# A change to a kernel

A Trainium2 kernel in raw Bass. Each change is traced through the code before it is run; then its result is given, and at the end why.

## The inputs

From the reference program:

~~~python
D_MODEL = 2048
BATCH = 1
SEQ = 256
DEPTH = 1
GRID_W = 64
D_ATTN = D_MODEL // 2
HEAD_DIM = 128
N_ATTN_HEADS = D_ATTN // HEAD_DIM
WIN_R = 8
WIN_C = 16
D_REC = D_MODEL - D_ATTN
REC_BLOCKS = 8
REC_BLOCK_W = D_REC // REC_BLOCKS
CONV_W = 4
C_RG = 8.0
D_IN_PROJ = 3 * D_ATTN + 2 * D_REC
D_FF = -(-8 * D_MODEL // (3 * 256)) * 256
D_PLE = 256
EPS = 1e-6
NEG_INF = -1e9
A_HEADS = D_MODEL // (2 * HEAD_DIM)
A_WIDTH = A_HEADS * HEAD_DIM
DILATED_PAIRS = ((128, 1), (512, 4), (2048, 16))
BLK = 128
ROPE_THETA = 500000.0
A_ROT_DIM = HEAD_DIM // 4
B_HEADS = D_MODEL // (2 * HEAD_DIM)
MLA_Q_RANK = D_MODEL // 4
MLA_KV_RANK = D_MODEL // 4
MLA_NOPE = 128
MLA_ROPE = 64
MLA_V = 128
B_WIDTH = B_HEADS * MLA_V
MIX_WIDTH = A_WIDTH + B_WIDTH
IN_SPLITS = [A_WIDTH, 2 * A_WIDTH, 3 * A_WIDTH, 3 * A_WIDTH + MLA_Q_RANK,
             3 * A_WIDTH + MLA_Q_RANK + MLA_KV_RANK]
IN_COLS = 3 * A_WIDTH + MLA_Q_RANK + MLA_KV_RANK + MLA_ROPE
PEER_HEADS = 8
PEER_N_KEYS = 128
def setup_inputs(seed=0):
    out = dict(first_inputs(seed))
    for name, value in second_inputs(seed + 1).items():
        if name != "x":
            out[name + "_2"] = value
    return out
def setup_inputs(seed=0):
    import zlib
    import numpy as np
    out = dict(_drawn_inputs(seed))
    spreads = {}
    factors = {'b_rg_a': 8.0, 'b_rg_i': 6.383, 'g_ple_pre': 3.607}
    for name, (base, spread) in spreads.items():
        noise = np.random.default_rng([zlib.crc32(name.encode()), seed]).standard_normal(out[name].shape)
        drawn = base * np.exp(spread * noise) if base else spread * noise
        out[name] = __import__('jax').numpy.asarray(drawn.astype(out[name].dtype))
    for name, factor in factors.items():
        out[name] = (out[name] * factor).astype(out[name].dtype)
    return out
~~~

## The kernel

This version passes the check below. Parts that the changes do not touch are left out, as marked.

~~~python
from contextlib import ExitStack, contextmanager
import numpy as np
import concourse.bass as bass
from concourse import mybir
ALU = mybir.AluOpType
ACT = mybir.ActivationFunctionType
AXX = mybir.AxisListType.X
F32 = mybir.dt.float32
F32R = mybir.dt.float32r
I32 = mybir.dt.int32
U32 = mybir.dt.uint32
P = 128
S = 256
T = S // P
D = 2048
KD = D // P
# ... lines 17 to 19 left out
GRID_W, ROWS = 64, S // 64
WIN_R, WIN_C = 8, 16
# ... lines 22 to 24 left out
KF = FF // P
# ... lines 26 to 28 left out
LAT = 512
# ... lines 30 to 33 left out
NEXP = NKEY * NKEY
NEB = NEXP // P
RAW = 4
PARTS = 4
WOVEN = 48
# ... lines 39 to 41 left out
BAND = 512
CH = 2048
SLOTS = 8
DOWN = KF
HID_Q = KF // 4
ADA_W = 512
ADA_G = 6 * D // ADA_W
ADA_EARLY = 1
ADA_DOWN = ADA_EARLY + KF // 4
ADA_FFN = ADA_DOWN + 7
ADA_U = ADA_FFN + 1
ADA_U_FIRST = WOVEN
ADA_U_STEPS = (ADA_G - ADA_U) * KD
DOWN_ADA = (ADA_FFN - ADA_DOWN) * KD
def down_ada(m):
    return range(max(m - 3, 0) * DOWN_ADA // (DOWN - 3), max(m - 2, 0) * DOWN_ADA // (DOWN - 3))
def down_ada_loads(m):
    def at(i):
        return max(0, 3 + -(-(2 * i - 6) * (DOWN - 3) // DOWN_ADA))
    return [i for i in range(2, DOWN_ADA // 2) if at(i) == m]
def down_ada_ends(g):
    return next(m for m in range(DOWN) if (g - ADA_DOWN + 1) * KD <= down_ada(m).stop)
ADA_SLOTS = 8
# ... lines 65 to 72 left out
N_IN = 40
# ... lines 74 to 91 left out
def build_program(nc, io):
    PLAN, N_CHUNKS = stream_plan()
    with ExitStack() as ctx:
        place = {}
        def sb(name, shape, dt=F32):
            place[name] = -(-nc.sbuf_base // 32) * 32
            return ctx.enter_context(nc.sbuf_tensor(name, shape, dt))
        def rounded(name, over, first, words):
            return nc.alloc_sbuf_tensor_at(name, [P, words], F32R, offset=place[over] + 4 * first)
        sems = {}
        def sem(name):
            if name not in sems:
                sems[name] = ctx.enter_context(nc.semaphore(name))
            return sems[name]
        ring = sb("ring", [P, SLOTS * CH])
        resid = sb("resid", [P, T, D])
        nat = sb("nat", [P, T, D])
        xT = sb("xT", [P, KD, S])
        aux = sb("aux", [P, 2, D])
        big = sb("big", [P, KF * S])
        misc = sb("misc", [P, 7168])
        cols = sb("cols", [P, NCOLS])
        ident = sb("ident", [P, P])
        ones = sb("ones", [P, P])
        rope_t = sb("rope_t", [P, T, 2 * (ROT_A + ROT_B)])
        pT = sb("pT", [P, 2, S])
        conv_tmp = sb("conv_tmp", [P, 2, S])
        modc = sb("modc", [P, 2, KD])
        ssq = sb("ssq", [P, T, 4])
        st = sb("st", [P, 32])
        stats = sb("stats", [P, T, 4, 6])
        mv = sb("mv", [P, T, 2])
        sp = sb("sp", [P, 4, 2 * RB])
        mxs = sb("mxs", [P, 2, 2 * T])
        den = sb("den", [P, 2, 2 * T])
# ... lines 127 to 148 left out
        bias1 = misc[:, 0:NH * 6 * GRID_W].rearrange("p (h r c) -> p h r c", h=NH, r=6)
        rg_w = misc[:, 3072:3072 + 32 * P].rearrange("p (z g b c) -> p z g b c", z=2, g=2, b=RB)
        scratch1 = misc[:, 3072:5120]
# ... lines 152 to 157 stand in the diff
        dot_sum = misc[:, 6656:7168].rearrange("p (b s) -> p b s", b=2)
        rotT = misc[:, 4096:4096 + 9 * S].rearrange("p (h s) -> p h s", h=9)
        rope_scr = misc[:, 4096:4096 + 4 * 288]
        scratch2 = misc[:, 4096:4096 + 1536]
        scratch3 = misc[:, 0:1536]
        heads_sq = misc[:, 6656:7168].rearrange("p (b s) -> p b s", b=2)
        subk = misc[:, 6400:6656].rearrange("p (a k) -> p a k", a=2)
        qb = misc[:, 0:2 * S].rearrange("p (b s) -> p b s", b=2)
# ... lines 166 to 186 left out
        ada_acc_u = auxf[:, 0:ADA_W]
        mod_rows_u = auxf[:, ADA_W:ADA_W + D]
        def beside(name, over, lo_over, lo_first):
            gap = (place[lo_over] - place[over]) // 4 + lo_first
            both = rounded(name, over, 0, gap + KD * S)
            hi = both[:, 0:KD * S].rearrange("p (k s) -> p k s", k=KD)
            lo = both[:, gap:gap + KD * S].rearrange("p (k s) -> p k s", k=KD)
            def pair(k):
                at = both[:, k * S:(k + 1) * S]
# ... lines 196 to 234 left out
        weight_dram = nc.dram_tensor("weight_dram", [P, NEB * S], F32).ap()
        ple_dram = nc.dram_tensor("ple_dram", [P, T * D], F32).ap()
        gelu_dram = nc.dram_tensor("gelu_dram", [P, NEB * S], F32).ap()
        mod_dram = nc.dram_tensor("mod_dram", [6, D], F32).ap()
        ada_loaded = [sem(f"ada_loaded{i}") for i in range(ADA_SLOTS // 2)]
        multiplied = sem("multiplied")
        taken = sem("taken")
        for n in ("x_in", "cols_in", "consts_in", "bias_in", "rg_in", "bias_masked", "dve_step", "act_step",
# ... lines 243 to 249 stand in the diff
                  "score_out", "out_ready", "out_done", "sk_in", "mixed_out", "iota_done",
                  "topk_exp_in", "topk_exp_out", "modc_ready", "softplus_in", "softplus_exp",
# ... lines 252 to 268 left out
        def wait_multiplied(eng, phase, j, it=0, per=0):
# ... lines 270 to 276 left out
        def ada_bank(g):
            return bank[0 if isinstance(g, int) and ADA_DOWN - 1 <= g < ADA_DOWN + 3 else 4]
        def wait_bank(pe, phase, o, it=0, per=0):
# ... lines 280 to 282 left out
        def loop(eng, n):
            return eng.Fori(0, n)
        class Steps:
# ... lines 286 to 297 left out
            def loop(self, n, per):
                with self.eng.Fori(0, n) as it:
                    start, self.off = self.n, it * per
                    yield it
                    assert self.n == start + per, (self.n - start, per)
                self.off = 0
                self.n = start + n * per
# ... lines 305 to 412 left out
        class PacedDVE:
# ... lines 414 to 418 left out
            def biased(self, h):
# ... lines 420 to 434 left out
                v.tensor_scalar(mxs[:, h % 2, T:2 * T], mxs[:, h % 2, 0:T], -1.0, None, ALU.mult).then_inc(
# ... lines 436 to 448 left out
            def low(self, h):
                v, kind, steps, g = self.v, self.kind, self.steps, self.off + h
                v.wait_ge(sem(f"{kind}_sq"), g + 1)
                if self.sums:
                    sq, total, done = self.sums
                    if h:
                        i = v.tensor_tensor(total, sq(0) if h == 1 else total, sq(h), ALU.add)
                        if h == NH - 1:
                            i.then_inc(done, 1)
                        else:
                            steps.link(i)
                v.scalar_tensor_tensor(out=self.lo[:, h, :], in0=bank[7][:, 0:S],
                                       scalar=self.gain_of(h), in1=self.hi[:, h, :].bitcast(F32), op0=ALU.mult,
                                       op1=ALU.subtract).then_inc(sem(f"{kind}_lo"), 1)
        class PacedACT:
# ... lines 464 to 483 left out
            def out(self, h):
# ... lines 485 to 487 left out
                a.activation(self.hi[:, h, :], ps, ACT.Copy, scale=self.gain_of(h)).then_inc(sem(f"{kind}_hi"), 1)
# ... lines 489 to 492 left out
        def split_turn_hi(a, name, n, hi, scale):
            for k in range(n):
                a.wait_ge(sem("x_turned"), TURN_AT[name] + k + 1)
                a.activation(hi[:, k, :], bank[4 + k % 4][:, 0:S], ACT.Copy, scale=scale(k)).then_inc(
# ... lines 497 to 508 left out
        def mod_lo(v, steps, name, k, hi, lo):
# ... lines 510 to 515 left out
            v.tensor_tensor(lo[:, k, :], pT[:, k % 2, :], hi[:, k, :].bitcast(F32), ALU.subtract).then_inc(
                sem("x_lo_out"), 1)
        def split_turn_lo(v, name, n, hi, lo, scale):
            for k in range(n):
                v.wait_ge(sem("x_hi_out"), TURN_AT[name] + k + 1)
                v.scalar_tensor_tensor(out=lo[:, k, :], in0=bank[4 + k % 4][:, 0:S], scalar=scale(k),
                                       in1=hi[:, k, :].bitcast(F32), op0=ALU.mult, op1=ALU.subtract).then_inc(
# ... lines 523 to 525 left out
        def _(sp_):
# ... lines 527 to 530 left out
            def ada_load(j, g, ada_to=ada_ring):
                s = 2 * j % ADA_SLOTS
                sp_.wait_ge(sem("ada_used"), KD * g + 2 * j + 2)
# ... lines 534 to 548 left out
            sp_.wait_ge(sem("ada_used"), ADA_SLOTS)
# ... lines 550 to 617 left out
            sp_.wait_ge(sem("mod_ready"), ADA_G)
# ... lines 619 to 628 left out
        def _(pe):
            pe.wait_ge(sem("pT_in"), 16)
            def pproj_panel(c):
# ... lines 632 to 634 left out
                for t in range(T):
                    for k in range(2):
                        at = (c % 2) * 2 * BAND + k * BAND
# ... lines 638 to 647 left out
            pe.wait_ge(sem("ones_set"), 1)
# ... lines 649 to 705 left out
            def wout_chunk(n, halves=range(T), between=None):
# ... lines 707 to 712 left out
                hi, lo = ((heads1_hi, heads1_lo), (rec1_hi, rec1_lo))[part]
                return moving_chunk(n, lambda t: wout_bank(2 * (i // 2) + t), of_half(hi, 4 * q),
                                    of_half(lo, 4 * q), q == 0, q == 1, halves, between)
            def mean(part):
                pe.wait_ge(sem("heads_summed"), part + 1)
                for t in range(T):
# ... lines 719 to 728 stand in the diff
            pe.wait_ge(sem("at1_lo"), NH)
            for n in range(N_IN + 1, N_IN + 13):
                if n == N_IN + 8:
                    pe.wait_ge(sem("rec_lo_out"), RB)
                wout_chunk(n).then_inc(multiplied, 1)
                if n in (N_IN + 2, N_IN + 5):
                    mean((n - N_IN) // 5)
            for n in range(N_IN + 13, N_IN + 16):
# ... lines 737 to 778 left out
            pe.wait_ge(sem("mod_ready"), ADA_DOWN - 1)
            def down_chunk(m, halves=range(T), between=None):
                half, q, c = m // (2 * HID_Q), m // 2 % HID_Q, 2 * (m // (2 * HID_Q)) + m % 2
                high_first = m == DOWN - 1 and 0 in halves
                if 0 in halves:
                    pe.wait_ge(sem("hi_ready" if high_first else "lo_ready"), SPLIT_DOWN + m + 1)
                    pe.wait_ge(sem("hid_ready"), half * HID_Q + q + 1)
                    if q == 0 and half:
                        pe.wait_ge(sem("mod_ready"), ADA_DOWN + 3)
# ... lines 788 to 802 left out
            def down_sums(m):
                if m == 2:
# ... lines 805 to 811 stand in the diff
            for m in range(DOWN - 3):
                down_chunk(m, between=lambda: down_sums(m)).then_inc(multiplied, 1)
            for m in range(DOWN - 3, DOWN):
                i = down_chunk(m, (0,))
                if m >= DOWN - 2:
                    i.then_inc(sem("down_half"), 1)
            for m in range(DOWN - 3, DOWN):
# ... lines 819 to 822 left out
            pe.wait_ge(sem("mod_ready"), ADA_FFN)
# ... lines 824 to 845 left out
                                    each=(lambda k: n4_next(4 * q + k)) if c == 0 else None)
            for k in range(4):
# ... lines 848 to 856 stand in the diff
            pe.wait_ge(sem("hn_ready"), 3)
            pe.wait_ge(sem("mod_ready"), ADA_U)
# ... lines 859 to 1108 left out
            with loop(pe, WOVEN // PARTS - 1) as it:
                for j in range(PARTS):
                    dots_of_block(j + PARTS, it)
            dots_of_block(ADA_U_FIRST, 0)
            for g in range(ADA_U, ADA_G):
                first = ADA_U_FIRST + 1 + (g - ADA_U) * KD
                with loop(pe, KD // PARTS) as it:
# ... lines 1116 to 1122 stand in the diff
            pe.wait_ge(sem("mod_ready"), ADA_G)
            def values_of_block(j, it, start=False, stop=False):
                pe.wait_ge(sem("lo_ready"), SPLIT_EXP + NEB + j + 1 + PARTS * it)
                if j % 2 == 0:
                    pe.wait_ge(sem("coef_ready"), j // 2 + 1 + PARTS // 2 * it)
                for t in reversed(range(T)):
                    if start and t == 0:
                        pe.wait_ge(sem("gelu_done"), NEB)
# ... lines 1131 to 1142 left out
            for t in range(T):
                for j in range(NEB - PARTS, NEB):
                    if t == 0:
                        pe.wait_ge(sem("lo_ready"), SPLIT_EXP + NEB + j + 1)
# ... lines 1147 to 1157 left out
        def _(a):
# ... lines 1159 to 1163 left out
            a.wait_ge(sem("ones_set"), 1)
# ... lines 1165 to 1170 left out
            def copy_out(phase, o, dst, it=0, per_chunks=0, chunk=0, func=ACT.Copy, width=BAND, signal=True):
# ... lines 1172 to 1175 left out
                return i
            def upper_in(n):
                a.wait_ge(raw_loaded[n % RAW], 16 * (n // RAW + 1))
# ... lines 1179 to 1184 stand in the diff
                    .then_inc(sem("ple_copied"), 1)
            a.wait_ge(sem("x_in"), 16 * T)
            a.activation(resid[:, 1, :], nat[:, 1, :], ACT.Square, accum_out=st[:, 1:2]).then_inc(sem("x_normed"), 1)
# ... lines 1188 to 1191 left out
            a.activation(nat[:, 1, :], nat[:, 1, :], ACT.Copy, scale=st[:, 17:18]).then_inc(sem("x_normed"), 1)
# ... lines 1193 to 1195 left out
            for k in range(KD):
                a.wait_ge(sem("x_turned"), TURN_AT["n1"] + k + 1)
                a.activation(x1_hi[:, k, :], bank[4 + k % 4][:, 0:S], ACT.Copy, scale=x_gain(k)).then_inc(
# ... lines 1199 to 1285 left out
            a.wait_ge(multiplied, N_IN)
# ... lines 1287 to 1295 left out
            def heads_out(c):
                for t in range(T):
                    wait_multiplied(a, "wout", 2 * c + 1)
                    a.activation(mixed1[:, t, c * BAND:(c + 1) * BAND], wout_bank(2 * c + t)[:, :], ACT.Copy,
                                 scale=st[:, 20 + t:21 + t]).then_inc(taken, 1)
            for i in range(4, 13):
                if i == 4:
                    heads_out(0)
                if i in (4, 6, 8):
                    heads_out(i // 2 - 1)
# ... lines 1306 to 1311 stand in the diff
                             accum_out=ssq[:, t, c:c + 1]).then_inc(sem("mixed_sq"), 1)
                a.wait_ge(sem("mixed_sq"), n + 1)
# ... lines 1314 to 1325 left out
            for t in range(T):
# ... lines 1327 to 1332 left out
                a.activation(nat[:, t, 1024:2048], resid[:, t, 1024:2048], ACT.Copy, scale=st[:, 16 + t:17 + t]).then_inc(
# ... lines 1334 to 1337 left out
            def ffn_upper(j, it=0):
                a.wait_ge(raw_loaded[j % RAW], 16 * ((SPLIT_GU + j) // RAW + 1) + 32 * it)
                wait_multiplied(a, "gateup", j - PARTS, it, 8)
                a.activation(ffn_hi[j % PARTS], ffn_raw[j % RAW], ACT.Copy).then_inc(sem("hi_ready"), 1)
            def gated(it, uppers):
                for j in range(4):
# ... lines 1344 to 1347 left out
                    for c in (2 * j, 2 * j + 1):
                        if c < uppers:
# ... lines 1350 to 1355 stand in the diff
                a.activation(ffn_hi[m % PARTS], ffn_raw[m % RAW], ACT.Copy).then_inc(sem("hi_ready"), 1)
            def hidden_hi(n):
# ... lines 1358 to 1360 left out
                a.activation(hid_part(n)[:, 0], hid_raw[n % HID_Q], ACT.Copy).then_inc(sem("hid_hi"), 1)
# ... lines 1362 to 1366 left out
            def down_out(o):
                wait_multiplied(a, "down", 2 * HID_Q * (o // 4) + 2 * HID_Q - 2 + o // 2 % 2)
                a.activation(nat[:, o % 2, o // 2 * BAND:(o // 2 + 1) * BAND], down_bank(o)[:, :], ACT.Copy)
# ... lines 1370 to 1372 left out
            for m in range(4, DOWN):
                if m % 2 == 0 and 2 <= m // 2 < 2 * HID_Q:
                    hidden_hi(m // 2)
# ... lines 1376 to 1381 stand in the diff
                a.activation(ffn_hi[j % PARTS], ffn_raw[j % RAW], ACT.Copy).then_inc(sem("hi_ready"), 1)
            def down_squares(t):
                for c in (2, 3):
                    if t == 0:
                        a.wait_ge(sem("down_half"), c - 1)
                    else:
                        wait_multiplied(a, "down", DOWN - 4 + c)
# ... lines 1389 to 1398 left out
            def n4_upper(k):
                a.wait_ge(sem("x_turned"), TURN_AT["n4"] + k + 1)
                a.activation(n4_hi[:, k, :], bank[4 + k % 4][:, 0:S], ACT.Copy, scale=n4_gain(k)).then_inc(
# ... lines 1402 to 1427 left out
            for j in range(4, 16):
                if j % 4 == 3:
                    if j == 7:
                        a.wait_ge(sem("root_taken"), 4)
                    for t in range(T):
# ... lines 1433 to 1438 stand in the diff
                             bias=st[:, 26 + t:27 + t]).then_inc(sem("hn_ready"), 1)
            def x_uppers(q):
# ... lines 1441 to 1445 left out
            a.activation(idle[:, 0:1], ones[:, 0:1], ACT.Sigmoid)
# ... lines 1447 to 1470 left out
            def lat_upper(k):
                a.wait_ge(sem("x_turned"), TURN_AT["n6"] + k + 1)
                a.activation(lat_hi[:, k, :], bank[4 + k % 4][:, 0:S], ACT.Copy, scale=lat_gain(k)).then_inc(
                    sem("x_hi_out"), 1)
            def heads_turned(chunk):
                turned, _, ta = turn_sems("tq")
                for e in range(*TURN_CHUNK[chunk]):
                    if e % 2:
                        a.wait_ge(turned, e + 1)
                        a.activation(natT[:, e - 1, :], bank[4 + e % 4][:, 0:S], ACT.Copy).then_inc(ta, 1)
# ... lines 1481 to 1484 left out
            def pair_out(i, o, half):
                for s in range(2):
                    at = (4 * (i % 2) + 2 * s) * S
                    wait_multiplied(a, "mla", i - UQR_AT)
                    a.activation(aux[:, half, at:at + 2 * S], out_bank("mla", o + s)[:, :], ACT.Copy).then_inc(taken, 1)
# ... lines 1490 to 1496 left out
            for i in range(4, P2_N - 3):
                at, s_ = (at2, i - 30) if i < 41 else (at3, i - 42)
# ... lines 1499 to 1570 left out
            def query(j, it):
# ... lines 1572 to 1574 left out
                a.activation(qb[:, j % 2, :], out_bank("pq", j)[:, 0:S], ACT.Copy).then_inc(taken, 1)
            def score_copy(j, it):
                a.wait_ge(sem("scores"), it * 8 + j + 1)
                a.activation(score[:, it * 8 + j, :], bank[4 + j % 2][:, 0:S], ACT.Copy).then_inc(sem("score_out"), 1)
# ... lines 1579 to 1587 left out
            def upper(j, it=0, first=False):
                a.wait_ge(raw_loaded[j % RAW], 16 * (SPLIT_EXP // RAW + j // RAW + 1) + 16 * it)
                if not first:
                    a.wait_ge(sem("expert_used"), j - PARTS + 1 + PARTS * it)
                a.activation(part_hi[j % PARTS], raw[j % RAW], ACT.Copy).then_inc(
                    sem("hi_ready"), 1)
            def gelu(j, it=0, first=False):
                a.wait_ge(sem("dots_summed"), j + 1 + PARTS * it)
                if j % 2 == 0 and not first:
                    a.wait_ge(gelu_stored[j // 2 % 2], 16 * (j // 4) + 16 * it)
                a.activation(gelu_out[:, j // 2 % 2, (j % 2) * S:(j % 2 + 1) * S],
                             dot_sum[:, j % 2, :], ACT.Gelu).then_inc(sem("gelu_done"), 1)
                if j % 2:
                    a.wait_ge(sem("gelu_done"), j + 1 + PARTS * it)
                    if isinstance(it, int):
                        a.dma_start(gelu_dram[:, (j - 1) * S:(j + 1) * S], gelu_out[:, j // 2 % 2, :]).then_inc(
                            gelu_stored[j // 2 % 2], 16)
                    else:
                        a.dma_start(gelu_dram[:, bass.ds(((j - 1) + PARTS * it) * S, 2 * S)],
                                    gelu_out[:, j // 2 % 2, :]).then_inc(gelu_stored[j // 2 % 2], 16)
            for j in range(WOVEN):
                upper(PARTS + j)
# ... lines 1610 to 1620 stand in the diff
                    a.wait_ge(sem("expert_used"), NEB + 2 * q - 2 + PARTS * it)
                a.activation(coef_hi[:, q % 2, :], weight_in[:, q % 2, :], ACT.Copy).then_inc(sem("coef_hi_ready"), 1)
            for j in range(PARTS):
                upper(NEB + j)
                gelu(NEB - PARTS + j)
# ... lines 1626 to 1642 left out
        def _(v):
# ... lines 1644 to 1646 left out
            def roots(count, eps, n=2, src=0, dst=16, parts=None):
                rms_n[0] += 1
                v.tensor_scalar(st[:, src:src + n], st[:, src:src + n], 1.0 / count, eps, ALU.mult, ALU.add)\
                    .then_inc(sem("rms_in"), 1)
                v.wait_ge(sem("root_out"), rms_n[0])
                got = st[:, 2:4] if n == 2 else st[:, 8:12]
                link(v.reciprocal(st[:, dst:dst + n], got))
            v.memset(ones[:, :], 1.0).then_inc(sem("ones_set"), 1)
            mark(v.memset(xrT[:, :, 0:2], 0.0))
            v.memset(xrT[:, :, 2 + S:XP], 0.0).then_inc(sem("xr_padded"), 1)
            v.wait_ge(sem("cols_in"), 16)
            lam = cols[:, COLS["lam"]:COLS["lam"] + 2 * RB]
            link(v.tensor_scalar(sp[:, 0, :], lam, -1.0, None, ALU.mult))
            v.tensor_tensor(sp[:, 0, :], sp[:, 0, :], lam, ALU.max).then_inc(sem("softplus_in"), 1)
# ... lines 1661 to 1673 left out
            v.memset(mxs[:, 0, 0:1], 0.0).then_inc(sem("root_taken"), 1)
# ... lines 1675 to 1682 left out
            def lower_in(n, part=None):
                v.wait_ge(sem("hi_ready"), n + 1)
                cs = slice(0, CH) if part is None else slice(part * CH // 2, (part + 1) * CH // 2)
                i = v.tensor_tensor(raw_lo[n % RAW][:, cs], ffn_raw[n % RAW][:, cs], ffn_hi[n % PARTS][:, cs].bitcast(F32),
                                    ALU.subtract)
                if part == 0:
                    mark(i)
                else:
                    i.then_inc(sem("lo_ready"), 1)
# ... lines 1692 to 1694 left out
            for k in range(KD):
                v.wait_ge(sem("x_hi_out"), TURN_AT["n1"] + k + 1)
                v.scalar_tensor_tensor(out=x1_lo[:, k, :], in0=bank[4 + k % 4][:, 0:S], scalar=x_gain(k),
                                       in1=x1_hi[:, k, :].bitcast(F32), op0=ALU.mult, op1=ALU.subtract).then_inc(
# ... lines 1699 to 1741 left out
            def bias_1(h, t):
                at = 2 - 2 * t
# ... lines 1744 to 1785 left out
            v.memset(mxs[:, 0, 0:1], 0.0).then_inc(sem("ada_used"), ADA_SLOTS)
            v.wait_ge(sem("ada_used"), ADA_SLOTS)
            v.memset(mxs[:, 0, 0:1], 0.0).then_inc(sem("ada_rowsum"), 1)
# ... lines 1789 to 1806 left out
            for b in range(RB):
# ... lines 1808 to 1810 left out
                v.scalar_tensor_tensor(out=rec1_lo[:, b, :], in0=recH[:, b * S:(b + 1) * S], scalar=gain("g_rec_out")(b),
                                       in1=rec1_hi[:, b, :].bitcast(F32), op0=ALU.mult, op1=ALU.subtract).then_inc(
                    sem("rec_lo_out"), 1)
            lower_in(N_IN + 6)
            v.tensor_reduce(conv_tmp[:, 1, :], rec1_sq.rearrange("p k s -> p s k"), AXX, ALU.add).then_inc(
                sem("heads_summed"), 1)
            lower_in(N_IN + 7)
            v.wait_ge(sem("cact_ready"), 1)
            def ada(k, g, ring_=ada_ring, acc=ada_acc):
# ... lines 1820 to 1835 stand in the diff
                v.tensor_tensor(mod_row[0:1, :], ada_bank(g)[0:1, 0:ADA_W], mod_row[0:1, :], ALU.add).then_inc(
                    sem("mod_ready"), 1)
            def some_ada(first):
                for k in range(first, first + 4):
                    ada(k % KD, k // KD)
            def mixed_in(n, t, c):
# ... lines 1842 to 1851 left out
                v.memset(mxs[:, 0, 0:1], 0.0).then_inc(sem("mixed_piece"), 1)
# ... lines 1853 to 1861 left out
            lower_in(N_IN + 8)
            mean_roots(1)
            v.memset(conv_tmp[:, :, :], 0.0).then_inc(sem("zeros_set"), 1)
            lower_in(N_IN + 9)
            some_ada(4)
            lower_in(N_IN + 10)
# ... lines 1868 to 1875 stand in the diff
            lower_in(N_IN + 13)
            lower_in(N_IN + 14)
            mixed_in(2, 0, 1)
            mixed_in(3, 1, 1)
            lower_in(N_IN + 15)
            for t in range(T):
# ... lines 1882 to 1896 left out
                v.memset(mxs[:, 0, 0:1], 0.0).then_inc(sem("root_taken"), 1)
# ... lines 1898 to 1933 left out
            def down_lower(m):
                v.wait_ge(sem("hi_ready"), SPLIT_DOWN + m + 1)
                v.tensor_tensor(raw_lo[m % RAW], ffn_raw[m % RAW], ffn_hi[m % PARTS].bitcast(F32), ALU.subtract)\
                    .then_inc(sem("lo_ready"), 1)
            def hidden_lo(n):
                v.wait_ge(sem("hid_hi"), n + 1)
                v.tensor_tensor(hid_part(n)[:, 1], hid_raw[n % HID_Q], hid_part(n)[:, 0].bitcast(F32),
                                ALU.subtract).then_inc(sem("hid_ready"), 1)
# ... lines 1942 to 1947 left out
            for m in range(3, DOWN):
                if m % 2 == 0 and 2 <= m // 2 < 2 * HID_Q:
                    hidden_lo(m // 2)
                if 2 * HID_Q + 6 <= m < 2 * HID_Q + 10:
# ... lines 1952 to 1954 left out
                    v.wait_ge(sem("row_in"), 16 * (T + 3))
                    mark(v.tensor_tensor(nat[:, o % 2, cs], nat[:, o % 2, cs], aux[:, 1, cs], ALU.mult))
# ... lines 1957 to 1971 stand in the diff
                v.tensor_tensor(raw_lo[j % RAW], ffn_raw[j % RAW], ffn_hi[j % PARTS].bitcast(F32), ALU.subtract)\
                    .then_inc(sem("lo_ready"), 1)
# ... lines 1974 to 1980 left out
            def down_taken(t, c):
                cs = slice(c * BAND, (c + 1) * BAND)
                v.wait_ge(sem("down_sq"), 2 * t + c - 1)
                v.tensor_tensor(nat[:, t, cs], down_bank(2 * c + t)[:, :], aux[:, 1, cs], ALU.mult).then_inc(taken, 1)
# ... lines 1985 to 1995 left out
            def n4_lower(k):
                v.wait_ge(sem("x_hi_out"), TURN_AT["n4"] + k + 1)
                v.scalar_tensor_tensor(out=n4_lo[:, k, :], in0=bank[4 + k % 4][:, 0:S], scalar=n4_gain(k),
                                       in1=n4_hi[:, k, :].bitcast(F32), op0=ALU.mult, op1=ALU.subtract).then_inc(
# ... lines 2000 to 2020 left out
            v.memset(mxs[:, 0, 0:1], 0.0).then_inc(sem("root_taken"), 1)
# ... lines 2022 to 2031 left out
            for j in range(4, 16):
# ... lines 2033 to 2039 left out
                    v.wait_ge(sem("modc_in"), 32)
                    v.tensor_scalar(modc[:, 0, :], modc[:, 0, :], 1.0, None, ALU.add).then_inc(sem("modc_ready"), 1)
# ... lines 2042 to 2048 stand in the diff
            def gated_sum(t):
                gated_piece(3, t)
# ... lines 2051 to 2059 left out
            def normed(t):
                link(v.tensor_scalar(st[:, 26 + t:27 + t], mv[:, t, 0:1], st[:, 16 + t:17 + t], -1.0, ALU.mult, ALU.mult))
                v.memset(mxs[:, 0, 0:1], 0.0).then_inc(sem("root_taken"), 1)
# ... lines 2063 to 2072 left out
            v.tensor_scalar(nat[:, 1, 0:D // 2], resid[:, 1, 0:D // 2], mv[:, 1, 0:1], st[:, 17:18],
                            ALU.subtract, ALU.mult).then_inc(sem("hn_ready"), 1)
# ... lines 2075 to 2095 left out
            def lat_norm(c):
# ... lines 2097 to 2103 left out
                for t in range(T):
                    at = lat[:, t, c * LAT:(c + 1) * LAT]
# ... lines 2106 to 2112 left out
            def lat_lower(k):
                v.wait_ge(sem("x_hi_out"), TURN_AT["n6"] + k + 1)
                v.scalar_tensor_tensor(out=lat_lo[:, k, :], in0=bank[4 + k % 4][:, 0:S], scalar=lat_gain(k),
                                       in1=lat_hi[:, k, :].bitcast(F32), op0=ALU.mult, op1=ALU.subtract).then_inc(
# ... lines 2117 to 2180 left out
            for i in range(3, P2_N - 3):
                at, s_ = (at2, i - 30) if i < 41 else (at3, i - 42)
# ... lines 2183 to 2187 left out
                if i == 11:
                    v.wait_ge(taken, out_no("qk2", 0))
                    v.wait_ge(sem("mod_out"), 16 * ADA_U)
# ... lines 2191 to 2197 left out
                if i in (11, 18, 22, 26):
                    v.memset(mxs[:, 0, 0:1], 0.0).then_inc(sem("rope_done"), 1)
                if i in TURN_CHUNK:
                    heads_turned(i)
                if i in (35, 36):
# ... lines 2203 to 2205 left out
                    if i == 36:
                        v.memset(mxs[:, 0, 0:1], 0.0).then_inc(sem("rotq_ready"), 1)
# ... lines 2208 to 2245 left out
            def scales2(t, then):
                one_root(t, 1.0, EPS_LN, mv[:, t, 1:2], then)
                link(v.tensor_scalar(st[:, 26 + t:27 + t], mv[:, t, 0:1], st[:, 16 + t:17 + t], -1.0, ALU.mult, ALU.mult))
                v.memset(mxs[:, 0, 0:1], 0.0).then_inc(sem("root_taken"), 1)
# ... lines 2250 to 2262 left out
            v.memset(mxs[:, 0, 0:1], 0.0).then_inc(sem("root_taken"), 1)
# ... lines 2264 to 2267 left out
            v.tensor_scalar(nat[:, 1, 0:D // 2], resid[:, 1, 0:D // 2], mv[:, 1, 0:1], st[:, 17:18],
                            ALU.subtract, ALU.mult).then_inc(sem("h2_ready"), 1)
            lower_in(SPLIT_PQ)
            v.wait_ge(sem("root_taken"), 8)
            v.memset(mxs[:, 0, 0:1], 0.0).then_inc(sem("score_out"), 2)
# ... lines 2273 to 2291 left out
            def lower(j, it=0):
                v.wait_ge(sem("hi_ready"), SPLIT_EXP + j + 1 + PARTS * it)
                v.tensor_tensor(part_lo[j % PARTS], raw[j % RAW],
                                part_hi[j % PARTS].bitcast(F32), ALU.subtract).then_inc(sem("lo_ready"), 1)
# ... lines 2296 to 2307 left out
            def shifted():
                val4 = tk_val.rearrange("p t h k -> p (t h) k")
                v.tensor_tensor(tk_abf[:, 0].rearrange("p t h k -> p (t h) k"), val4,
                                val4[:, :, 0:1].to_broadcast([P, T * 2, 16]), ALU.subtract).then_inc(
# ... lines 2312 to 2316 left out
            def hot(t, a_):
                at = tk_ab[:, a_, t * 32:(t + 1) * 32]
# ... lines 2319 to 2338 left out
            def all_chosen():
                v.memset(mxs[:, 0, 0:1], 0.0).then_inc(sem("chosen"), 1)
# ... lines 2341 to 2426 left out
            def coefficients_lo(q, it=0):
                v.wait_ge(sem("coef_hi_ready"), q + 1 + PARTS // 2 * it)
                v.tensor_tensor(coef_lo[:, q % 2, :], weight_in[:, q % 2, :], coef_hi[:, q % 2, :].bitcast(F32),
                                ALU.subtract).then_inc(sem("coef_ready"), 1)
# ... lines 2431 to 2441 stand in the diff
                    g = ADA_U + i // KD - 1
                    at = (g - ADA_U) * ADA_W
                    v.wait_ge(sem("ada_rowsum"), g + 2)
                    v.tensor_tensor(mod_rows_u[0:1, at:at + ADA_W], ada_bank(g)[0:1, 0:ADA_W],
# ... lines 2446 to 2453 stand in the diff
                    coefficients(q + 1, it)
                    coefficients_lo(q + 1, it)
                    lower(NEB + PARTS + 2 * q, it)
                    lower(NEB + PARTS + 2 * q + 1, it)
            coefficients(NEB // 2 - 1)
            coefficients_lo(NEB // 2 - 1)
# ... lines 2460 to 2474 left out
        def _(g_):
# ... lines 2476 to 2493 left out
            for half in range(2):
                q = slice(GRID_W * half, GRID_W * (half + 1))
                rest = GRID_W - WIN_C
                lo = bias1[q, :, :, WIN_C:GRID_W].rearrange("p h r c -> p (h r) c")
                hi = bias1[q, :, :, 0:rest].rearrange("p h r c -> p (h r) c")
# ... lines 2499 to 2507 left out
            g_.wait_ge(multiplied, N_IN)
            for t in range(T):
                g_.dma_start(resid[:, t, :], io["x"][0, t * P:(t + 1) * P, :]).then_inc(sem("row_in"), 16)
            g_.wait_ge(multiplied, N_IN + 8)
            row_in(aux[:, 0, :], "g_mix_post", sem("row_in"))
            def mod_piece(g):
                at = bass.ds(g * ADA_W, ADA_W) if not isinstance(g, int) else slice(g * ADA_W, (g + 1) * ADA_W)
                flat = mod_dram.rearrange("(o m) d -> o (m d)", o=1)
                if not isinstance(g, int):
                    g_.wait_ge(sem("mod_out"), 16 * g)
                    g_.nop(nofuse=True)
                g_.dma_start(mod_row[0:1, :], io["b_ada"][:, at]).then_inc(sem("mod_b_in"), 16)
                g_.wait_ge(sem("mod_ready"), g + 1)
                g_.nop(nofuse=True)
                g_.dma_start(flat[:, at], mod_row[0:1, :]).then_inc(sem("mod_out"), 16)
# ... lines 2523 to 2525 left out
            row_in(aux[:, 1, :], "g_ffn_post", sem("row_in"))
            row_in(aux[:, 0, :], "g_ple_post", sem("row_in"))
# ... lines 2528 to 2531 left out
            g_.wait_ge(sem("mod_out"), 16 * ADA_FFN)
# ... lines 2533 to 2537 left out
            g_.wait_ge(sem("mod_out"), 16 * ADA_U)
# ... lines 2539 to 2586 left out
            g_.wait_ge(sem("mod_ready"), ADA_G)
            def load_pair(q, it=0):
                at = slice(2 * q * S, (2 * q + 2) * S) if isinstance(it, int) else \
                    bass.ds((2 * q + PARTS * it) * S, 2 * S)
                g_.dma_start(weight_in[:, q % 2, :], weight_dram[:, at]).then_inc(pair_loaded[q % 2], 16)
                g_.dma_start(gelu_in[:, q % 2, :], gelu_dram[:, at]).then_inc(pair_loaded[q % 2], 16)
# ... lines 2593 to 2595 left out
            for b in range(2):
                g_.wait_ge(gelu_stored[b], 16 * NEB // 4)
            g_.wait_ge(sem("expert_used"), NEB)
            g_.wait_ge(sem("mod_u_out"), 16)
            done = 0
            for n, (name, m) in enumerate(((None, G2), ("ln2_g", 0), ("ln2_b", 0), (None, None))):
                rounds = NEB // PARTS // 4 if n < 3 else NEB // PARTS - 1 - done
                with loop(g_, rounds) as it:
                    for q in range(2):
                        g_.wait_ge(sem("coef_ready"), q + 1 + PARTS // 2 * done + PARTS // 2 * it)
# ... lines 2606 to 2683 left out
~~~

## The check

Each version is built for the chip and then run in the instruction-level simulator with its race detector on. The run must end, and the outputs must be finite and agree with the reference within bounds. A version can fail by a data race, a semaphore race, a deadlock, NaN or inf, wrong values, a read of memory that it has not written, or a refusal by the build. The simulator fills memory that was never written with NaN and refuses most reads of bytes that still belong to an earlier tile.

## Change 1, to the kernel above

~~~diff
--- before.py
+++ after.py
@@ -152,6 +152,9 @@
         ada_ring = misc[:, 0:ADA_SLOTS * ADA_W].rearrange("p (s c) -> p s c", s=ADA_SLOTS)
         ada_acc = misc[:, 4096:4096 + ADA_W]
         mod_row = misc[:, 5120:5120 + ADA_W]
+        ones_r = rounded("ones_r", "ones", 0, P)[:, :]
+        ada_hi, ada_lo = (rounded(n, "misc", at, ADA_W)[:, :] for n, at in (("ada_hi", 4608), ("ada_lo", 5632)))
+        ada_hi_u, ada_lo_u = (rounded(n, "aux", at, ADA_W)[:, :] for n, at in (("ada_hi_u", 2560), ("ada_lo_u", 3072)))
         ada_ring_u = misc[:, 2048:2048 + ADA_SLOTS * ADA_W].rearrange("p (s c) -> p s c", s=ADA_SLOTS)
         silu_g = misc[:, 6144:6656].rearrange("p (b s) -> p b s", b=2)
         up_sum = misc[:, 6656:7168].rearrange("p (b s) -> p b s", b=2)
@@ -243,7 +246,7 @@
                   "pool_step", "ones_set", "rms_in", "root_out", "hn_ready", "xr_padded",
                   "conv_done", "gates", "gates_taken", "gates_ready", "rec_b2", "rec_root",
                   "rec_scan", "rec_sum", "rec_sq", "row_in", "ssq_in", "resid_piece", "silu_done",
-                  "ada_used", "ada_sum", "ada_rowsum", "mod_ready", "mod_b_in", "mod_out",
+                  "ada_used", "ada_rounded", "ada_sum", "ada_rowsum", "mod_ready", "mod_b_in", "mod_out",
                   "cact_ready", "modc_in", "misc_in", "lat_ready", "rope_done", "rotq_ready",
                   "rows_in", "h2_ready", "scores", "staged", "zeros_set", "hi_ready", "lo_ready",
                   "expert_used", "gelu_done", "coef_raw", "coef_hi_ready", "coef_ready",
@@ -719,10 +722,10 @@
                     m = pe.matmul(bank[5][:, 2 * part + t:2 * part + t + 1], conv_tmp[:, part, t * P:(t + 1) * P],
                                   ones[:, 0:1], start=True, stop=True)
                 m.then_inc(sem("means"), 1)
-            def ada_sum(g, acc=ada_acc):
+            def ada_sum(g, hi=ada_hi, lo=ada_lo):
                 pe.wait_ge(sem("ada_sum"), g + 1)
-                m = pe.matmul(ada_bank(g)[0:1, 0:ADA_W], ones[:, 0:1], acc, start=True, stop=True)
-                m.then_inc(sem("ada_rowsum"), 1)
+                pe.matmul(ada_bank(g)[:, 0:ADA_W], ones_r, hi, start=True, stop=False)
+                pe.matmul(ada_bank(g)[:, 0:ADA_W], ones_r, lo, start=False, stop=True).then_inc(sem("ada_rowsum"), 1)
             pe.wait_ge(sem("at1_lo"), 4)
             pe.wait_ge(taken, out_no("wout", 0))
             wout_chunk(N_IN, between=lambda: at1.values(NH - 1)).then_inc(multiplied, 1)
@@ -805,7 +808,7 @@
                     pe.wait_ge(taken, out_no("down", 0))
                     ada_sum(ADA_DOWN - 1)
                 for g in range(ADA_DOWN, ADA_FFN - 1):
-                    if m == down_ada_ends(g) - 1:
+                    if m == down_ada_ends(g):
                         if g >= ADA_DOWN + 3:
                             pe.wait_ge(taken, out_no("down", 4))
                         ada_sum(g)
@@ -848,9 +851,10 @@
                 n4_turn(k)
             for j in range(13):
                 pgate_chunk(j).then_inc(multiplied, 1)
-            ada_sum(ADA_FFN)
             for j in range(13, 16):
                 m = pgate_chunk(j, (0,))
+                if j == 13:
+                    ada_sum(ADA_FFN)
             m.then_inc(sem("pgate_half"), 1)
             for j in range(13, 16):
                 pgate_chunk(j, (1,)).then_inc(multiplied, 1)
@@ -1116,7 +1120,7 @@
                     for j in range(PARTS):
                         dots_of_block(first + j, it)
                 dots_of_block(first + KD, 0) if g == ADA_G - 1 else None
-                ada_sum(g, ada_acc_u)
+                ada_sum(g, ada_hi_u, ada_lo_u)
             for j in range(ADA_U_FIRST + ADA_U_STEPS + 2, NEB):
                 dots_of_block(j, 0)
             pe.wait_ge(sem("score_out"), 2 + 16)
@@ -1179,6 +1183,10 @@
                 if n >= PARTS:
                     a.wait_ge(multiplied, n - PARTS + 1)
                 a.activation(ffn_hi[n % PARTS], ffn_raw[n % RAW], ACT.Copy).then_inc(sem("hi_ready"), 1)
+            def ada_upper(g, acc=ada_acc, hi=ada_hi):
+                a.wait_ge(sem("ada_used"), ADA_SLOTS + KD * g + KD)
+                a.wait_ge(sem("ada_rowsum"), g + 1)
+                a.activation(hi, acc, ACT.Copy).then_inc(sem("ada_rounded"), 1)
             def ple_out(o):
                 a.wait_ge(sem("pproj_done"), o // 2 + 1)
                 a.activation(pproj_out[:, o % 2, o // 2 * BAND:(o // 2 + 1) * BAND], bank[o % 4][:, :], ACT.Copy)\
@@ -1306,6 +1314,8 @@
                 if i == 6:
                     root(6, 10)
                 upper_in(N_IN + 3 + i)
+                if i == 11:
+                    ada_upper(0)
             def mixed_squares(n, t, c):
                 a.wait_ge(sem("mixed_piece"), n + 1)
                 a.activation(bank[5][:, :], mixed1[:, t, c * BAND:(c + 1) * BAND], ACT.Square,
@@ -1350,6 +1360,7 @@
                             ffn_upper(PARTS + c, it)
                         else:
                             down_upper(c - uppers)
+                ada_upper(ADA_EARLY + it)
             def down_upper(m):
                 a.wait_ge(raw_loaded[m % RAW], 16 * ((SPLIT_DOWN + m) // RAW + 1))
                 wait_multiplied(a, "down", m - PARTS)
@@ -1376,6 +1387,9 @@
                 if 2 * HID_Q + 2 <= m < 2 * HID_Q + 6:
                     down_out(m - 2 * HID_Q - 2)
                 down_upper(m)
+                for g in range(ADA_DOWN, ADA_FFN):
+                    if m == down_ada_ends(g):
+                        ada_upper(g)
             def pgate_upper(j):
                 a.wait_ge(raw_loaded[j % RAW], 16 * ((SPLIT_PG + j) // RAW + 1))
                 wait_multiplied(a, "pgate", j - PARTS)
@@ -1433,6 +1447,8 @@
                         gate_out(j // 4 - 1, t)
                 if j > 4:
                     pgate_upper(j)
+                if j == 13:
+                    ada_upper(ADA_FFN)
             def n5_half(t, first, last):
                 a.wait_ge(sem("root_taken"), 5 + t)
                 a.activation(nat[:, t, first:last], resid[:, t, first:last], ACT.Identity, scale=st[:, 16 + t:17 + t],
@@ -1610,11 +1626,16 @@
                 gelu(j, first=j < PARTS)
                 if j in EXP_AT:
                     choice_exp(EXP_AT[j])
-            done = WOVEN // PARTS - 1
-            with loop(a, NEB // PARTS - 2 - done) as it:
+            for g in range(ADA_U, ADA_G):
+                with loop(a, KD // PARTS) as it:
+                    for j in range(PARTS):
+                        upper(WOVEN + (g - ADA_U) * KD + PARTS + j, it)
+                        gelu(WOVEN + (g - ADA_U) * KD + j, it)
+                ada_upper(g, ada_acc_u, ada_hi_u)
+            with loop(a, (NEB - WOVEN - ADA_U_STEPS) // PARTS - 1) as it:
                 for j in range(PARTS):
-                    upper((2 + done) * PARTS + j, it)
-                    gelu((1 + done) * PARTS + j, it)
+                    upper(WOVEN + ADA_U_STEPS + PARTS + j, it)
+                    gelu(WOVEN + ADA_U_STEPS + j, it)
             def coefficients_hi(q, it=0, first=False):
                 a.wait_ge(sem("coef_raw"), q + 1 + PARTS // 2 * it)
                 if not first:
@@ -1820,16 +1841,18 @@
                 s = k % ADA_SLOTS
                 v.wait_ge(ada_loaded[s // 2], 16 * (KD // ADA_SLOTS) * g + 16 * (k // ADA_SLOTS + 1))
                 if k == 0:
-                    v.wait_ge(sem("ada_rowsum"), g + 1)
+                    if not isinstance(g, int) or g:
+                        v.wait_ge(sem("ada_sum"), g)
                     i = v.tensor_scalar(acc, ring_[:, s, :], cact[:, k:k + 1], None, ALU.mult)
                 else:
                     v.wait_ge(sem("ada_used"), ADA_SLOTS + KD * g + k)
                     i = v.scalar_tensor_tensor(out=acc, in0=ring_[:, s, :], scalar=cact[:, k:k + 1],
                                                in1=acc, op0=ALU.mult, op1=ALU.add)
                 i.then_inc(sem("ada_used"), 1)
-            def ada_end(g):
-                v.wait_ge(sem("ada_used"), ADA_SLOTS + KD * g + KD)
-                v.memset(mxs[:, 0, 1:2], 0.0).then_inc(sem("ada_sum"), 1)
+            def ada_end(g, acc=ada_acc, hi=ada_hi, lo=ada_lo):
+                v.wait_ge(sem("ada_rounded"), g + 1)
+                v.wait_ge(sem("ada_rowsum"), g + 1)
+                v.tensor_tensor(lo, acc, hi.bitcast(F32), ALU.subtract).then_inc(sem("ada_sum"), 1)
             def ada_row(g):
                 v.wait_ge(sem("ada_rowsum"), g + 2)
                 v.wait_ge(sem("mod_b_in"), 16 * g + 16)
@@ -1868,8 +1891,8 @@
             some_ada(8)
             lower_in(N_IN + 11)
             some_ada(12)
+            lower_in(N_IN + 12)
             ada_end(0)
-            lower_in(N_IN + 12)
             v.wait_ge(sem("row_in"), 16 * (T + 1))
             mixed_in(0, 0, 0)
             mixed_in(1, 1, 0)
@@ -1957,15 +1980,20 @@
                 if m == 3:
                     ada_row(ADA_DOWN - 1)
                 for g in range(ADA_DOWN, ADA_FFN):
-                    if m == down_ada_ends(g) + 2:
+                    if m == down_ada_ends(g) + 3:
                         ada_row(g)
                 for i in down_ada(m):
+                    if i % KD == 0 and i:
+                        down_lower(m)
+                        ada_end(ADA_DOWN + i // KD - 1)
                     ada(i % KD, ADA_DOWN + i // KD)
-                    if i % KD == KD - 1:
-                        ada_end(ADA_DOWN + i // KD)
-                down_lower(m)
+                ends = down_ada(m).stop
+                if not any(i % KD == 0 and i for i in down_ada(m)):
+                    down_lower(m)
+                if ends % KD == 0 and ends in range(down_ada(m).start + 1, ends + 1):
+                    ada_end(ADA_DOWN + ends // KD - 1)
             for g in range(ADA_DOWN, ADA_FFN - 1):
-                if down_ada_ends(g) + 2 >= DOWN:
+                if down_ada_ends(g) + 3 >= DOWN:
                     ada_row(g)
             def pgate_lower(j):
                 v.wait_ge(sem("hi_ready"), SPLIT_PG + j + 1)
@@ -2042,7 +2070,7 @@
                 if 5 <= j < 13:
                     ada(2 * (j - 5), ADA_FFN)
                     ada(2 * (j - 5) + 1, ADA_FFN)
-                if j == 12:
+                if j == 13:
                     ada_end(ADA_FFN)
             ada_row(ADA_FFN)
             lower_in(SPLIT_P2)
@@ -2431,11 +2459,13 @@
             for j in range(WOVEN, NEB):
                 if j == NEB - 2:
                     coefficients_lo(0)
+                i = j - ADA_U_FIRST
                 lower(j + PARTS - 1)
+                if i in range(KD, ADA_U_STEPS + 1, KD):
+                    ada_end(ADA_U + i // KD - 1, ada_acc_u, ada_hi_u, ada_lo_u)
                 dots_summed(j)
                 if j == NEB - 3:
                     coefficients(0)
-                i = j - ADA_U_FIRST
                 if i == 0:
                     v.wait_ge(sem("mod_u_in"), 16)
                 if i in (KD + 2, 2 * KD + 2, 3 * KD + 2, 4 * KD + 2):
@@ -2446,8 +2476,6 @@
                                     mod_rows_u[0:1, at:at + ADA_W], ALU.add).then_inc(sem("mod_ready"), 1)
                 if 0 <= i < ADA_U_STEPS:
                     ada(i % KD, ADA_U + i // KD, ada_ring_u, ada_acc_u)
-                    if i % KD == KD - 1:
-                        ada_end(ADA_U + i // KD)
             lower(NEB + PARTS - 1)
             with loop(v, NEB // PARTS - 1) as it:
                 for q in range(2):
~~~

### Trace

1. Hunks in order.
- Names: `ones_r` (F32R over `ones`), `ada_hi` misc 4608:5120, `ada_lo` misc 5632:6144, `ada_hi_u` aux 2560:3072, `ada_lo_u` aux 3072:3584.
- New semaphore `ada_rounded`.
- PE `ada_sum`: one fp32 matmul to row 0 becomes two F32R matmuls (hi, lo) to all 128 rows of `ada_bank(g)`.
- PE: `down_sums` runs `ada_sum(g)` at `down_ada_ends(g)`, one chunk later; `ada_sum(ADA_FFN)` moves after `pgate_chunk(13, (0,))`; the `_u` call takes the new operands.
- ACT: `ada_upper` is added, with calls at i == 11, the end of `gated`, `m == down_ada_ends(g)`, j == 13 of pgate, and after each group of the split expert loop.
- DVE: `ada(0, g)` waits `ada_sum` instead of `ada_rowsum`; `ada_end` now writes lo; `ada_end(0)` follows `lower_in(N_IN + 12)`; the down loop is rewritten; `ada_row` comes one m later; pgate and expert `ada_end` move later.

2. Constants. D_FF = 22 * 256 = 5632, so KF = 44 and DOWN = 44. HID_Q = 11, ADA_G = 24, ADA_DOWN = 12, ADA_FFN = 19, ADA_U = 20, KD = 16, DOWN_ADA = 112, ADA_U_STEPS = 64.

3. Space. No allocation grows. In misc, `ada_acc` is 4096:4608, hi 4608:5120, `mod_row` 5120:5632, lo 5632:6144 and `silu_g` starts at 6144, so these are disjoint. In aux, `mod_rows_u` is 512:2560, with hi_u and lo_u after it. Other expert-phase users of aux stand in left-out lines.

4. Operands. `ones_r` [P,P] is stationary, hi and lo [P,512] are moving, and the output is 512 fp32, one bank. The first matmul has `start=True` and the second `start=False`, which is the accumulation chain of the Trainium skill's PSUM page. The old row-0 write also covered all 512 columns. Who writes `ones_r`? Only `v.memset(ones[:, :], 1.0)`, under the F32 name; the bytes are 1.0, and PE waits `ones_set` early. Whether the builder requires an F32R writer under that name is not printed; the Trainium skill does not say.

5. Protocol of one group. `ada_used` starts at 8 and is 24 + 16g after `ada(15, g)`; `ada_upper(g)` waits `ADA_SLOTS + KD * g + KD`, which matches. `ada_rowsum` starts at 1 by the memset and is g + 2 after `ada_sum(g)`; `ada_upper(g)` and `ada_end(g)` wait g + 1, so the previous sum has released hi and lo. `ada_end(g)` must run exactly once for `ada_sum` to be g + 1, because PE waits `ada_sum >= g + 1`. `ada(0, g)` waits `ada_sum >= g`, so lo(g-1) has read acc before it is overwritten; lo itself waits ACT's read through `ada_rounded`. The design is sound if each group ends once.

6. Group 0. Could ACT's i == 11 and DVE's `ada_end(0)` wait on each other? `upper_in(N_IN + 14)` needs N_IN + 11 chunks multiplied, that is chunk N_IN + 10, whose lower is issued before `some_ada(8)`. DVE reaches `some_ada(12)` after `lower_in(N_IN + 11)`, whose upper is earlier on ACT. Then `ada_upper(0)` proceeds, and `ada_end(0)` with it. No cycle.

7. Gate/up groups are g = 1..11. `ada_upper(ADA_EARLY + it)` ends `gated`; the DVE `ada_end` calls there are left out, so their position against that wait cannot be traced.

8. Down-loop ranges. `down_ada(m)` is (m-3)*112//41 up to (m-2)*112//41.
- m = 3: 0..2.
- m = 8: 5*112//41 = 13 to 6*112//41 = 16, so i = 13, 14, 15.
- m = 9: 16 to 19, so i = 16, 17, 18.
- m = 14: 30 to 32; m = 15: 32 to 35.
- m = 20: 46 to 49; m = 26: 62 to 65; m = 32: 79 to 81; m = 38: 95 to 98.
- m = 43: 109 to 112.

`down_ada_ends` for g = 12..18 is therefore 8, 14, 20, 26, 32, 38, 43.

9. DVE at m = 8. No i is a multiple of 16, so `down_lower(8)` runs after the three `ada` steps. Then `ends` = 16, `ends % KD == 0`, and 16 is in range(14, 17): `ada_end(12)` runs. ACT at m = 8 does `down_upper(8)` then `ada_upper(12)`, so the wait `ada_rounded >= 13` is met. lo(12) is written and `ada_sum` becomes 13.

10. DVE at m = 9. The first i is 16: `if i % KD == 0 and i:` holds, so `down_lower(9)` runs and then `ada_end(ADA_DOWN + 16 // 16 - 1)`, which is `ada_end(12)` again. Does either guard exclude the other? The first looks at the start of a range, the second at the stop of one; when a group ends exactly at a range boundary, both fire, in consecutive m. So group 12 ends twice. `ada_sum` becomes 14 with nothing done for group 13.

11. Is the second write of lo ordered after PE's read? `ada_sum(12)` on PE runs inside `down_chunk(8)`, after `ada_sum >= 13`, and reads `ada_lo`. The second `ada_end(12)` waits `ada_rounded >= 13` (already met) and `ada_rowsum >= 13`, given by `ada_sum(11)` at m == 2. It does not wait for 14, which is what PE's sum of group 12 posts. `down_lower(9)` waits `hi_ready` for 9; ACT's `down_upper(9)` waits only `m - PARTS` = chunk 5 of "down". `ada_row(12)`, which would wait 14, comes at m == 11. The odd m = 9 has no `hidden_lo` call, and its printed waits do not reach chunk 8's sum. So a DVE write of misc 5632:6144 stands unordered against the PE read of the same bytes. Equal values do not order the accesses.

12. Consequence for group 13. PE at m = 14 waits `ada_sum >= 14`, already met at DVE's m = 9. ACT writes hi(13) at its m = 14 and DVE lo(13) at its m = 14; neither is ordered before the PE matmuls by that wait any more. PE can therefore read group 12's hi and lo or a half-written one. At m = 14/15 the boundary is 32 in both ranges, so `ada_end(13)` doubles too and `ada_sum` runs two ahead. Later groups (16g boundaries 48, 64, 80, 96) fall inside ranges and end once, but every later PE wait is satisfied early.

13. Other places. Group 18 ends once at m = 43 (112 is no start). In pgate, `ada_upper(19)` follows `pgate_upper(13)` and `ada_end(19)` is at j == 13, after `ada` steps at j = 5..12; the counts match except for the surplus in `ada_sum`. In the expert part, `i in range(KD, 65, KD)` gives `ada_end(20..23)` once each, before `ada(0, g+1)`. ACT trip counts: 48 + 64 + (128 - 112 - 4) = 124 gelus, with the last four following as before. No cycle is visible.

14. Weighing. The duplicate `ada_end(12)` occurs at build-time-fixed indices on every schedule. Its write of `ada_lo` has no edge from PE's read, and the surplus count removes the order for groups 13 onward. The surplus increments come from DVE in order and only satisfy waits early, so no hang follows from them. Wrong scale values would come behind the race. A refusal over `ones_r` is possible but unsupported by printed lines. The forecast is a data race on `ada_lo`/`ada_hi` in the down phase.

Verdict before the run: it fails with a data race (chance of passing: 5 in 100).

### Result

The version read memory that it had not written, or went out of bounds.

~~~text
RuntimeError: Attempt to read data for sbuf tensor ones_r_49 (id: 29) accessed memory that's potentially conflicting with
  - ones (line 98, 
~~~

## Trying a fix

The message, cut after "(line 98,", refuses a read through `ones_r_49`, because its bytes belong to `ones`. `rounded("ones_r", "ones", 0, P)` makes a second tensor at that place, and the only printed write is `v.memset(ones[:, :], 1.0)`, under the first name. `ada_sum` then reads `ones_r`. Writing the alias instead would make the fp32 reads of `ones`, such as the one in `mean`, the foreign ones. A repair needs one tensor with two dtype views, and a write in the F32R dtype: so `ones_r` becomes a bitcast of `ones`, filled by a `tensor_scalar` of a broadcast 1.0. The run stopped before the separate fault of trace steps 10 to 12: `if i % KD == 0 and i:` ends groups 12 and 13 twice. Both tests must ask for a boundary strictly inside the range.

~~~diff
--- before.py
+++ after.py
@@ -153,5 +153,5 @@
         ada_acc = misc[:, 4096:4096 + ADA_W]
         mod_row = misc[:, 5120:5120 + ADA_W]
-        ones_r = rounded("ones_r", "ones", 0, P)[:, :]
+        ones_r = ones[:, :].bitcast(F32R)
         ada_hi, ada_lo = (rounded(n, "misc", at, ADA_W)[:, :] for n, at in (("ada_hi", 4608), ("ada_lo", 5632)))
         ada_hi_u, ada_lo_u = (rounded(n, "aux", at, ADA_W)[:, :] for n, at in (("ada_hi_u", 2560), ("ada_lo_u", 3072)))
@@ -1673,5 +1673,7 @@
                 got = st[:, 2:4] if n == 2 else st[:, 8:12]
                 link(v.reciprocal(st[:, dst:dst + n], got))
-            v.memset(ones[:, :], 1.0).then_inc(sem("ones_set"), 1)
+            link(v.memset(mxs[:, 0, 0:1], 1.0))
+            v.tensor_scalar(ones_r, mxs[:, 0, 0:1].to_broadcast([P, P]), 1.0, None, ALU.mult).then_inc(
+                sem("ones_set"), 1)
             mark(v.memset(xrT[:, :, 0:2], 0.0))
             v.memset(xrT[:, :, 2 + S:XP], 0.0).then_inc(sem("xr_padded"), 1)
@@ -1984,10 +1986,10 @@
                         ada_row(g)
                 for i in down_ada(m):
-                    if i % KD == 0 and i:
+                    if i % KD == 0 and i > down_ada(m).start:
                         down_lower(m)
                         ada_end(ADA_DOWN + i // KD - 1)
                     ada(i % KD, ADA_DOWN + i // KD)
                 ends = down_ada(m).stop
-                if not any(i % KD == 0 and i for i in down_ada(m)):
+                if not any(i % KD == 0 and i > down_ada(m).start for i in down_ada(m)):
                     down_lower(m)
                 if ends % KD == 0 and ends in range(down_ada(m).start + 1, ends + 1):
~~~

Both dtypes now name one tensor, so the read has no foreign owner, and `ones_set` rises only after the F32R write; no space is added. Groups 12 and 13 end once, at m = 8 and 14, and 14 to 17 once inside their ranges, so `ada_sum` matches PE's waits. Risks are the broadcast operand, the added `link`, the F32R view of an F32 tensor, and left-out users of `aux` or the full-height bank. These leave the outcome somewhat better than even. Chance of passing: 62 in 100.

The patched version passed the check.

The run confirms that `ones_r` reads are accepted and that no later fault stops the version; it was not run on a chip. The view mends the ownership conflict, and the two guards mend the double end of groups 12 and 13, though neither hunk was tested alone. Nothing of the change is given up. The text before the run asks for "a write in the F32R dtype", but the message objects to the tensor, not the dtype, so the broadcast write and its `link` are more than that conflict needs. Where `link` is defined rests on left-out lines.

## Why change 1 failed

The check's rule decides: most reads of bytes that still belong to an earlier tile are refused, and by the message the read of `ones_r` is one of them. `ones_set` orders the write before the read but does not change the owner. Before the change the printed readers used `ones` itself. `ada_hi` and `ada_lo` are also laid over other tensors, but ACT and DVE write them under those names before PE reads them. By the code a chip would read 1.0 either way, after `ones_set`; for this fault only the checker objects (not run on a chip).

The double end has another rule: PE's wait for `ada_sum` is for at least a count, so it protects `ada_hi` and `ada_lo` only while each group posts one increment. A surplus increment satisfies the next group's wait before its data is written.

The trace in hindsight. Step 4 reached the place and stopped. It asked who writes `ones_r`, found "Only `v.memset(ones[:, :], 1.0)`, under the F32 name", and let "the bytes are 1.0" stand as enough, moving the doubt to the builder. Step 14 then called a refusal "possible but unsupported by printed lines". The check's own sentence supports it. The read at `ada_sum(0)` also comes well before the down loop.

Steps 8 to 10 hold on the doubled ends of group 12, and step 12 on those of group 13. That fault is in the printed code, but its race was never seen in a run, since the failing version stopped on `ones_r`. The patched version does not have it: the guard asks for `i > down_ada(m).start`, so a group that ended with the previous range is not ended again.

To carry over. When a change lays a new tensor over an old one's bytes, check that some instruction writes them through the new tensor before its first read, or read them through a view of the old tensor instead. A semaphore and the right bytes do not satisfy this simulator's ownership check.
